# A change to a kernel

A Trainium2 kernel in Tile. Each change is traced through the code before it is run; then its result is given, and at the end why.

## The inputs

From the reference program:

~~~python
D_MODEL = 1024
BATCH = 1
SEQ = 256
DEPTH = 2
GRID_W = 64
N_GROUPS = 4
GROUP_W = D_MODEL // N_GROUPS
NA_HEADS = 4
NA_HEAD_DIM = GROUP_W // NA_HEADS
WIN_H = 8
WIN_W = 16
RWKV_HEADS = 4
RWKV_HEAD_DIM = GROUP_W // RWKV_HEADS
DECAY_LORA = 32
AAA_LORA = 32
GATE_LORA = 64
LN_X_EPS = 64e-5
POOL_GROUPS = 4
POOL_CH = GROUP_W // POOL_GROUPS
POOL_WINDOWS = (2, 4, 8, 16)
CONV_K = 3
FFN_DIM = 7 * D_MODEL // 2
N_EXPERTS = 8
TOP_K = 2
EXPERT_FFN = 7 * D_MODEL // 2
MOE_BLOCK = 256
N_DENSE = (DEPTH + 1) // 2
N_MOE = DEPTH // 2
RMS_EPS = 1e-6
RW_SHIFT_W = 3 * GROUP_W + DECAY_LORA + AAA_LORA
IN_W = 3 * GROUP_W + RW_SHIFT_W + GATE_LORA + GROUP_W + 3 * GROUP_W
kernel_name = 'hybrid_parallel_groups_encoder'
_drawn_inputs = setup_inputs
def setup_inputs(seed: int = 0) -> dict:
    key = jax.random.key(seed)
    keys = iter(jax.random.split(key, 32))
    def nrm(shape, std):
        return std * jax.random.normal(next(keys), shape, jnp.float32)
    def unif(shape, lo, hi):
        return jax.random.uniform(next(keys), shape, jnp.float32, lo, hi)
    G, L = GROUP_W, DEPTH
    return {
        'x': nrm((BATCH, SEQ, D_MODEL), 1.0),
        'c': nrm((BATCH, D_MODEL), 1.0),
        'ada_w': nrm((L, D_MODEL, 6 * D_MODEL), 0.5 * D_MODEL ** -0.5),
        'ada_b': nrm((L, 6 * D_MODEL), 0.02),
        'norm_g': 1.0 + nrm((L, 4, D_MODEL), 0.05),
        'w_in': nrm((L, D_MODEL, IN_W), D_MODEL ** -0.5),
        'w_out': nrm((L, N_GROUPS * G, D_MODEL), (N_GROUPS * G) ** -0.5),
        'na_rpb': nrm((L, NA_HEADS, 2 * WIN_H - 1, 2 * WIN_W - 1), 0.05),
        'rw_mu': unif((L, 2, RW_SHIFT_W), 0.0, 1.0),
        'rw_w0': unif((L, 2, G), -6.0, -1.0),
        'rw_w2': nrm((L, 2, DECAY_LORA, G), 0.5 * DECAY_LORA ** -0.5),
        'rw_a0': nrm((L, 2, G), 0.1),
        'rw_a2': nrm((L, 2, AAA_LORA, G), 0.5 * AAA_LORA ** -0.5),
        'rw_k_k': 0.85 + nrm((L, G), 0.05),
        'rw_k_a': 1.0 + nrm((L, G), 0.05),
        'rw_r_k': nrm((L, RWKV_HEADS, RWKV_HEAD_DIM), 0.1),
        'rw_lnx_w': 1.0 + nrm((L, G), 0.05),
        'rw_lnx_b': nrm((L, G), 0.02),
        'rw_g2': nrm((L, GATE_LORA, G), GATE_LORA ** -0.5),
        'pool_w': nrm((L, POOL_GROUPS, POOL_CH, POOL_CH), POOL_CH ** -0.5),
        'pool_scale': 1.0 + nrm((L, G), 0.1),
        'conv_w': nrm((L, CONV_K, G), CONV_K ** -0.5),
        'ffn_w1': nrm((N_DENSE, D_MODEL, FFN_DIM), D_MODEL ** -0.5),
        'ffn_w3': nrm((N_DENSE, D_MODEL, FFN_DIM), D_MODEL ** -0.5),
        'ffn_w2': nrm((N_DENSE, FFN_DIM, D_MODEL), FFN_DIM ** -0.5),
        'router_w': nrm((N_MOE, D_MODEL, N_EXPERTS), D_MODEL ** -0.5),
        'moe_w1': nrm((N_MOE, N_EXPERTS, D_MODEL, EXPERT_FFN), D_MODEL ** -0.5),
        'moe_w3': nrm((N_MOE, N_EXPERTS, D_MODEL, EXPERT_FFN), D_MODEL ** -0.5),
        'moe_w2': nrm((N_MOE, N_EXPERTS, EXPERT_FFN, D_MODEL), EXPERT_FFN ** -0.5),
    }
def setup_inputs(seed=0):
    import zlib
    import numpy as np
    out = dict(_drawn_inputs(seed))
    spreads = {}
    factors = {'na_rpb': 5.584, 'rw_w2': 4.566, 'rw_a0': 2.911, 'rw_lnx_w': 3.311, 'rw_lnx_b': 8.0}
    for name, (base, spread) in spreads.items():
        noise = np.random.default_rng([zlib.crc32(name.encode()), seed]).standard_normal(out[name].shape)
        drawn = base * np.exp(spread * noise) if base else spread * noise
        out[name] = __import__('jax').numpy.asarray(drawn.astype(out[name].dtype))
    for name, factor in factors.items():
        out[name] = (out[name] * factor).astype(out[name].dtype)
    return out
~~~

## The kernel

This version passes the check below. Parts that the changes do not touch are left out, as marked.

~~~python
from contextlib import ExitStack
import numpy as np
import concourse.bass as bass
import concourse.tile as tile
from concourse import mybir
from concourse._compat import with_exitstack
F32 = mybir.dt.float32
# ... lines 8 to 13 stand in the diff
AX = mybir.AxisListType
PSUM = bass.MemoryType.PSUM
T = 256
D = 1024
KB = D // 128
# ... lines 19 to 21 left out
NE = 8
FFN_IT = 14
EXP_IT = 7
WINDOWS = (2, 4, 8, 16)
SH_M, SC_M, GT_M, SH_F, SC_F, GT_F = range(6)
_PC = [("mu", 14), ("w0", 4), ("a0", 4), ("kk", 2), ("ka", 2), ("rk", 2), ("lnw", 2), ("lnb", 2),
       ("ps", 2), ("cw", 6), ("ng", 32), ("ab", 48)]
PCO = {}
_o = 0
for _n, _w in _PC:
    PCO[_n] = _o
# ... lines 33 to 39 stand in the diff
for _n, _w in _CST:
    CSO[_n] = (_o, _w)
    _o += _w
NCST = _o
NLV = 5
# ... lines 45 to 47 left out
def _constants():
    c = {}
    p = np.arange(128)
# ... lines 51 to 59 left out
    same = h[:, None] == h[None]
    c["m1s"] = np.concatenate([same & (s[:, None] < t2), same & (s[:, None] > t2)], axis=1) * 1.0
    c["m1i"] = np.concatenate([s[:, None] <= t, s[:, None] >= t], axis=1) * 1.0
    c["m3"] = np.concatenate([same & (t2 < s[:, None]), same & (t2 > s[:, None])], axis=1) * 1.0
    tt = np.arange(T)
    r = np.zeros((128, 2, T))
    r[:, 0] = (tt % 64 != 0)
    r[:, 1] = (tt % 64 != 63)
    c["rst"] = r.reshape(128, -1)
    pi = np.zeros((128, 2, T))
    for g, w in enumerate(WINDOWS):
        lo = np.clip(tt - w // 2, 0, T)
# ... lines 72 to 78 stand in the diff
    cs2 = np.concatenate([c["rst"], c["pinv"]], axis=1).astype(np.float32)
    lx = np.zeros((128, NLV + 1, 2, 128))
    for l in range(-1, NLV):
        b = 1 << (l + 1)
        sb, tb = s[:, None] // b, t2[None] // b
        up = (sb % 2 == 0) & (tb == sb + 1)
        dn = (sb % 2 == 1) & (tb == sb - 1)
        lx[:, l + 1, 0] = up & same
        lx[:, l + 1, 1] = dn & same
    msk = lx.reshape(128, -1).astype(np.float32)
    return cst, cs2, msk
@with_exitstack
def kernel_body(ctx, tc, x, cc, cst, cst2, msk, ada, pcol, lora, poolw, rpb, win, winl, wout,
                               ffn, router, moe, out, stop=None):
    nc = tc.nc
    pe, act, dve, pool = nc.tensor, nc.scalar, nc.vector, nc.gpsimd
    per = ctx.enter_context(tc.tile_pool(name="per", bufs=1))
    wp = ctx.enter_context(tc.tile_pool(name="wp", bufs=2))
    psum = ctx.enter_context(tc.tile_pool(name="psum", bufs=4, space=PSUM))
    def pa(name="pa"):
        return psum.tile([128, 512], F32, name=name, tag="A", bufs=4)
    def pb(name="pb"):
        return psum.tile([128, 512], F32, name=name, tag="B", bufs=4)
    cs = per.tile([128, NCST], F32, name="cs")
    mk = per.tile([128, (NLV + 1) * 256], U8, name="mk")
    xr = per.tile([128, 2, D], F32, name="xr")
    cB = per.tile([128, D], F32, name="cB")
    pcs = [per.tile([128, NPC], F32, name=f"pcs{l}") for l in range(2)]
    mods = [per.tile([128, 6, KB], F32, name=f"mods{l}") for l in range(2)]
# ... lines 108 to 127 stand in the diff
    def mm(o, a, b, start=True, stop=True):
        pe.matmul(o, a, b, start=start, stop=stop)
    def mm3(o, ah, al, bh, bl, start, stop):
        pe.matmul(o, ah, bh, start=start, stop=False)
        pe.matmul(o, ah, bl, start=False, stop=False)
        pe.matmul(o, al, bh, start=False, stop=stop)
    NR, NH = 3, 2
    xw = {"pool": None, "r": 0, "h": 0, "nr": 0, "nh": 0}
    def slot(kind, base, extra, tag, dt, name):
        xw[kind] += 1
        if xw["pool"] is not None and xw[kind] % (base + extra) >= base:
            return xw["pool"].tile([128, 2048], dt, name=name, tag="x" + tag, bufs=extra)
        return wp.tile([128, 2048], dt, name=name, tag=tag, bufs=base)
    def raw_chunk(src, w=2048):
        raw = slot("r", NR, xw["nr"], "raw", F32, "raw")
        nc.sync.dma_start(raw[:, :w], src)
        return raw
    def chunk(src, w=2048):
        raw = raw_chunk(src, w)
        hi = slot("h", NH, xw["nh"], "hi", F32R, "whi")
        xw["h"] -= 1
        lo = slot("h", NH, xw["nh"], "lo", F32R, "wlo")
        act.activation(hi[:, :w], raw[:, :w], AF.Copy)
# ... lines 151 to 164 stand in the diff
            act.activation(dst[:, hf * 512:(hf + 1) * 512], p, AF.Copy)
    def ada_chunk(l, v, ch):
        raw = raw_chunk(ada[l, v, ch])
        js = slice(2 * ch, 2 * ch + 2)
        for j in range(2):
            k = 2 * ch + j
            w = raw[:, j * D:(j + 1) * D]
            dve.tensor_tensor_reduce(w, w, cB, scale=1.0, scalar=P(l, "ab", v * KB + k), op0=OP.mult, op1=OP.add,
                                     accum_out=mods[l][:, v, k:k + 1])
# ... lines 174 to 185 left out
    def use_lnexp():
        pl = act.preload_act_table_set("natural_log_exp_and_others")
        if pin["last"] is not None:
            tc.add_manual_dep(pl.ins, pin["last"].ins.name, NOSYNC, reason="table set after its last user")
        pin["pl"] = pl
    def after_pl(i):
        if pin["pl"] is not None:
            tc.add_manual_dep(i.ins, pin["pl"].ins.name, NOSYNC, reason="table set before its first user")
            pin["pl"] = None
        return i
    def other_set(i):
        pin["last"] = i
    def rsqrt_of(dst, src, scale, eps):
        after_pl(act.activation(dst, src, AF.Ln, scale=scale, bias=eps))
        act.activation(dst, dst, AF.Exp, scale=-0.5)
    def rstd_of(parts):
        n = len(parts[0])
        ss = per.tile([128, 2, 2], F32, name="ss", tag="ss", bufs=2)
# ... lines 204 to 210 stand in the diff
            rsqrt_of(rs, rs, 1.0 / D, epsc[:, 0:1])
        else:
            rsqrt_of(rs, ss[:, :, 0], 1.0 / D, epsc[:, 0:1])
        return rs
    HALF = [slice(0, 512), slice(512, 1024)]
    def x_halves():
        return [[xr[:, tb, h] for h in HALF] for tb in range(2)]
    def h_transposed(l, w, v_sh, al):
        HH, HL = [], []
        rs = rstd_of(x_halves())
        dg = per.tile([128, 2, 128], F32, name="dg", tag="dg", bufs=1)
        for tb in range(2):
            dve.tensor_scalar(dg[:, tb, :], ident, rs[:, tb:tb + 1], None, op0=OP.mult)
        for k2 in range(KB // 2):
            p = pb("ht").rearrange("p (j t) -> p j t", j=2)
            for j in range(2):
                k = 2 * k2 + j
                for tb in range(2):
                    mm(p[:, j, tb * 128:(tb + 1) * 128], xr[:, tb, k * 128:(k + 1) * 128], dg[:, tb, :])
            hf = al("hf")
            for j in range(2):
                k = 2 * k2 + j
                act.activation(hf[:, j, :], p[:, j, :], AF.Identity, scale=gcol[l][:, w, k:k + 1],
                               bias=mods[l][:, v_sh, k:k + 1])
            hh, hl = al("hhi", F32R), al("hlo", F32R)
            dve.tensor_copy(hh, hf)
            dve.tensor_sub(hl, hf, hh.bitcast(F32))
# ... lines 238 to 244 stand in the diff
                dve.tensor_mul(y, y, gtB[:, HALF[i]])
        for tb in range(2):
# ... lines 247 to 255 stand in the diff
                return slot_(name, dt).rearrange("p (e t) -> p e t", e=2)
            def n8(name):
                return slot_(name).rearrange("p (n f) -> p n f", n=8)
            def bd4(name):
                b = slot_(name).rearrange("p (n h t) -> p n h t", n=4, h=2)
# ... lines 261 to 265 left out
            HS = [slice(0, 64), slice(64, 128)]
# ... lines 267 to 286 left out
            hh, hl = h_transposed(l, 0, SH_M, et)
# ... lines 288 to 341 left out
            def rw_prep(hp):
# ... lines 343 to 380 left out
                bc = et("bc")
# ... lines 382 to 386 left out
                for e in range(2):
                    for n, src in (("B", c4(bc)[:, e]), ("A", ar[e][:, :, 0, :]), ("K", c4(kf)[:, e]),
# ... lines 389 to 392 left out
                    yield
                st_r[hp] = dict(eP=eP, ar=ar, bc=c4(bc), B=B)
            mx = mk.rearrange("p (l e f) -> p l e f", l=NLV + 1, e=2)
            m1s = C("m1s").rearrange("p (e h t) -> p e h t", e=2, h=2)
            m1i = C("m1i").rearrange("p (e t) -> p e t", e=2)
# ... lines 398 to 405 stand in the diff
                arb = n8("arb")
                ark = n8("ark")
                X, nT, XT, ak, sB, sK, sV, Ub, Sb = [[None, None] for _ in range(9)]
                for e in range(2):
                    X[e] = v4(slot_("X"))
                    act.activation(X[e], ident[:, None, :].to_broadcast([128, 4, 128]), AF.Copy)
                    p = pb("s1").rearrange("p (c m t) -> p c m t", c=4, m=2)
                    for c in range(4):
                        mm(p[:, c], flat(B["B"][e], c), ar[e][:, c])
# ... lines 415 to 530 left out
            def out_proj(ci, y, first, last):
                yh, yl = et("yhi", F32R), et("ylo", F32R)
# ... lines 533 to 540 left out
                for tb in range(2):
                    ts = slice(tb * 128, (tb + 1) * 128)
# ... lines 543 to 548 left out
            def attention():
# ... lines 550 to 567 left out
                for tb in range(2):
                    ts = slice(tb * 128, (tb + 1) * 128)
# ... lines 570 to 617 left out
            def wide(name):
                return mp.tile([128, 2, T + 32], F32, name=name, tag="wide", bufs=3)
            def pooling():
# ... lines 621 to 632 left out
                for g, w in enumerate(WINDOWS):
                    dst = sa if g % 2 == 0 else sb
# ... lines 635 to 650 left out
            def conv():
                b_ = et("cb")
                c_ = et("cc")
                pr = wide("cpr")[:, :, 0:T + 2]
# ... lines 655 to 703 left out
            for _ in chain(fill(FILL[0]), rw_prep(0), fill(FILL[1])):
                pass
            weave(rw_core(0), 41, chain(attention(), rw_prep(1), pooling(), conv()), WV[0])
            weave(rw_core(1), 41, chain(fill(FILL[2]), outs(), fill(9)), WV[1])
            bcast_col(gtB, gcol[l][:, 1, :])
            for _ in out_proj(3, yrw, False, True):
                pass
# ... lines 711 to 718 stand in the diff
            nf = len(fillers)
            def up(it):
                g = []
                for w in range(2):
                    hi, lo = chunk(ffn[it, w])
                    hi = hi.rearrange("p (b k f) -> p b k f", b=2, k=KB)
                    lo = lo.rearrange("p (b k f) -> p b k f", b=2, k=KB)
                    p = pb(f"g{w}").rearrange("p (b t) -> p b t", b=2)
                    for b in range(2):
                        for k in range(KB):
                            mm3(p[:, b, :], hi[:, b, k, :], lo[:, b, k, :], hh[k // 2][:, k % 2, :],
                                hl[k // 2][:, k % 2, :], k == 0, k == KB - 1)
                    g.append(p)
                sg = fp.tile([128, 2, T], F32, name="sg")
                other_set(act.activation(sg, g[0], AF.Silu))
                dve.tensor_mul(sg, sg, g[1])
                ah = fp.tile([128, 2, T], F32R, name="ah")
                al = fp.tile([128, 2, T], F32R, name="al")
                split(ah, al, sg)
                return ah, al
            def down(it, ah, al):
                hi, lo = chunk(ffn[it, 2])
                hi = hi.rearrange("p (b f) -> p b f", b=2)
                lo = lo.rearrange("p (b f) -> p b f", b=2)
                for tb in range(2):
                    ts = slice(tb * 128, (tb + 1) * 128)
                    for hf in range(2):
                        for b in range(2):
                            mm3(ya[tb][hf], ah[:, b, ts], al[:, b, ts], hi[:, b, HALF[hf]], lo[:, b, HALF[hf]],
                                it == 0 and b == 0, it == FFN_IT - 1 and b == 1)
            prev = None
            done = 0
            for it in range(FFN_IT):
                a = up(it)
                if prev is not None:
                    down(it - 1, *prev)
                prev = a
                while done < nf and done * FFN_IT < (it + 1) * nf:
                    fillers[done]()
                    done += 1
            use_lnexp()
            bcast_col(gtB, gcol[l][:, 3, :])
            down(FFN_IT - 1, *prev)
# ... lines 762 to 837 stand in the diff
                    ks = slice(k * 128, (k + 1) * 128)
                    p = pa("gx").rearrange("p (m s) -> p m s", m=2)
                    for m, s in ((0, hh), (1, hl)):
                        for tb in range(2):
                            mm(p[:, m, 0:w], s[:, tb, ks], cols[:, tb, 0:w], tb == 0, tb == 1)
                    act.activation(xe[:, k, :, 0:w], p[:, :, 0:w], AF.Copy)
                return xe
            def onehot(dst, ps):
                for tb in range(2):
                    dve.tensor_scalar(dst[:, tb, :], C("iota"), ps[:, tb:tb + 1], None, op0=OP.is_equal)
            def slot_gate(oh, g, i):
                p = pa("sg")
                for tb in range(2):
                    mm(p[:, 0:1], oh[:, tb, :].bitcast(F32), g[:, tb:tb + 1], tb == 0, tb == 1)
                dve.tensor_copy(gsl[:, i:i + 1], p[:, 0:1])
            def up(src, xe, eo, it):
                so = slice(eo * 128, eo * 128 + 128)
                g = []
                for w in range(2):
                    p = pb(f"e{w}")
                    for hf in range(2):
                        hi, lo = chunk(src(it, 2 * w + hf))
                        hi = hi.rearrange("p (k f) -> p k f", k=4)
                        lo = lo.rearrange("p (k f) -> p k f", k=4)
                        for j in range(4):
                            k = 4 * hf + j
                            mm3(p, xe[:, k, 0, so], xe[:, k, 1, so], hi[:, j, :], lo[:, j, :],
# ... lines 865 to 871 stand in the diff
                p = pa("aT")
                for j in range(4):
                    pe.transpose(p[:, j * 128:(j + 1) * 128], sg[:, j * 128:(j + 1) * 128], ident)
                ah = ep.tile([128, 4, 128], F32R, name="ah")
                al = ep.tile([128, 4, 128], F32R, name="al")
                p = p.rearrange("p (j s) -> p j s", j=4)
                act.activation(ah, p, AF.Copy)
                dve.tensor_sub(al, p, ah.bitcast(F32))
                return ah, al
            def down(src, ye, ah, al, it):
                for hf in range(2):
                    hi, lo = chunk(src(it, 4 + hf))
                    hi = hi.rearrange("p (j f) -> p j f", j=2)
                    lo = lo.rearrange("p (j f) -> p j f", j=2)
                    for j in range(2):
                        jj = 2 * hf + j
                        for c in range(2):
# ... lines 889 to 895 stand in the diff
                oT = ep.tile([128, 2, 128], F32R, name="oT", bufs=1)
                act.activation(oT, po[:, 0:256].rearrange("p (b s) -> p b s", b=2), AF.Copy)
                yh = ep.tile([128, 2, 512], F32R, name="yh", bufs=1)
                yl = ep.tile([128, 2, 512], F32R, name="yl", bufs=1)
                for c in range(2):
                    act.activation(yh[:, c, :], ye[c], AF.Identity, scale=gsl[:, gi:gi + 1])
                    dve.scalar_tensor_tensor(yl[:, c, :], ye[c], gsl[:, gi:gi + 1], yh[:, c, :].bitcast(F32),
# ... lines 903 to 913 stand in the diff
            def fixed(e):
                return lambda it, i: moe[(e * EXP_IT + it) * 6 + i]
            ohs = {}
            xes = {}
            def prepare(pr):
                oh = ep.tile([128, 2, 2, 128], F32R, name="oh", tag="oh", bufs=2)
# ... lines 920 to 966 stand in the diff
                    base = nc.sync.value_load(ox[0:1, i:i + 1], min_val=0, max_val=(NE - 1) * EXP_IT * 6)
# ... lines 968 to 974 stand in the diff
                        for q, a in ((0, posm), (1, gate)):
                            dve.scalar_tensor_tensor(tmp, a[:, tb, :], 1.0, es, op0=OP.mult, op1=OP.mult,
                                                     accum_out=pe2[:, q, tb:tb + 1])
                    dve.tensor_scalar(pe2[:, 0, :], pe2[:, 0, :], -128.0, None, op0=OP.add)
                    oh = ep.tile([128, 2, 128], F32R, name="oho", tag="oh", bufs=2)
                    onehot(oh, pe2[:, 0, :])
                    slot_gate(oh, pe2[:, 1, :], NE + i)
                    xe = gather(oh, 128)
                    yo = [pa("yo0"), pa("yo1")]
                    for it in range(EXP_IT):
                        a = mid(up(src, xe, 0, it))
                        down(src, yo, *a, it)
# ... lines 987 to 995 stand in the diff
    for ch in range(4):
        ada_chunk(0, SC_M, ch)
        ada_chunk(0, SH_M, ch)
    mixer(0, [lambda v=v: ada_vec(0, v) for v in (GT_M, SC_F, SH_F)])
    if stop == 1:
        nc.sync.dma_start(out, xr)
# ... lines 1002 to 1005 left out
    if stop == 2:
        nc.sync.dma_start(out, xr)
        return
    mixer(1, [lambda v=v: ada_vec(1, v) for v in (SC_F, SH_F, GT_F)])
    if stop == 3:
# ... lines 1011 to 1017 stand in the diff
    f = np.float32
    o = {}
    o["x"] = g["x"].reshape(2, 128, D).transpose(1, 0, 2)
    o["cc"] = g["c"]
    o["cst"], o["cst2"], o["msk"] = _constants()
    o["ada"] = g["ada_w"].reshape(L, D, 6, 4, 2, 128).transpose(0, 2, 3, 5, 4, 1).reshape(L, 6, 4, 128, 2048)
    def colw(a, n):
        return a.reshape(a.shape[:-1] + (n, 128))
    pc = np.zeros((L, 128, NPC), f)
# ... lines 1027 to 1056 left out
    col = np.arange(64)
# ... lines 1058 to 1072 left out
    for i, pr in enumerate(pairs):
        if pr is None:
            wi[:, i] = w[:, :, 512:768].reshape(L, KB, 128, 256).transpose(0, 2, 1, 3).reshape(L, 128, 2048)
        else:
            wi[:, i] = np.stack([blk(pr[0]), blk(pr[1])], axis=2).reshape(L, 128, 2048)
    o["win"] = wi
    o["winl"] = blk(R0 + 768).reshape(L, 128, 1024)
    wo = g["w_out"].reshape(L, 4, 2, 128, D).transpose(0, 1, 3, 2, 4).reshape(L, 4, 128, 2048)
    o["wout"] = wo[:, [0, 2, 3, 1]]
    ff = np.zeros((FFN_IT, 3, 128, 2048), f)
    for i, n in enumerate(("ffn_w1", "ffn_w3")):
        a = g[n][0].reshape(KB, 128, FFN_IT, 2, 128)
# ... lines 1085 to 1091 stand in the diff
        mo[:, :, 2 * i:2 * i + 2] = a.transpose(0, 4, 1, 3, 2, 5).reshape(NE, EXP_IT, 2, 128, 2048)
    a = g["moe_w2"][0].reshape(NE, EXP_IT, 2, 2, 128, D)
    mo[:, :, 4:6] = a.transpose(0, 1, 2, 4, 3, 5).reshape(NE, EXP_IT, 2, 128, 2048)
    o["moe"] = mo.reshape(NE * EXP_IT * 6, 128, 2048)
    return {k: np.ascontiguousarray(v) for k, v in o.items()}
_INS = ["x", "cc", "cst", "cst2", "msk", "ada", "pcol", "lora", "poolw", "rpb", "win", "winl", "wout", "ffn",
        "router", "moe"]
# ... lines 1099 to 1116 left out
~~~

## The check

Each version is built for the chip and then run in the instruction-level simulator with its race detector on. The run must end, and the outputs must be finite and agree with the reference within bounds. A version can fail by a data race, a semaphore race, a deadlock, NaN or inf, wrong values, a read of memory that it has not written, or a refusal by the build. The simulator fills memory that was never written with NaN and refuses most reads of bytes that still belong to an earlier tile. Tile gives a tile its slot at its first write; tiles of one tag take their slots in the order in which the code first writes them, while other ready work may be reordered; a deadlock over slots is found when the kernel is built.

## Change 1, to the kernel above

~~~diff
--- before.py
+++ after.py
@@ -8,6 +8,7 @@
 F32R = mybir.dt.float32r
 U8 = mybir.dt.uint8
 I32 = mybir.dt.int32
+BF = mybir.dt.bfloat16
 U32 = mybir.dt.uint32
 AF = mybir.ActivationFunctionType
 OP = mybir.AluOpType
@@ -33,7 +34,7 @@
     _o += _w
 NPC = _o
 _CST = [("ident", 128), ("i2", 64), ("bones", 128), ("bones64", 128), ("m1s", 256), ("m1i", 128), ("m3", 256),
-        ("iota", 128), ("tris", 128),
+        ("iota", 128), ("it8", 8), ("tris", 128),
         ("ones", 128)]
 CSO = {}
 _o = 0
@@ -72,7 +73,8 @@
         hi = np.clip(tt - w // 2 + w, 0, T)
         pi[(g % 2) * 64:(g % 2) * 64 + 64, g // 2] = 1.0 / (hi - lo)
     c["pinv"] = pi.reshape(128, -1)
-    c["iota"] = np.broadcast_to(p[None], (128, 128))
+    c["iota"] = np.broadcast_to(p[None] + 1, (128, 128))
+    c["it8"] = np.broadcast_to(np.arange(8)[None], (128, 8))
     c["tris"] = (p[:, None] < p[None]) * 1.0
     c["ones"] = np.ones((128, 128))
     cst = np.concatenate([np.asarray(c[n], np.float32) for n, _ in _CST], axis=1)
@@ -108,20 +110,26 @@
     gcol = [per.tile([128, 4, KB], F32, name=f"gcol{l}") for l in range(2)]
     epsc = per.tile([128, 3], F32, name="epsc")
     gtB = per.tile([128, D], F32, name="gtB")
-    rt = per.tile([128, KB, NE], F32, name="rt")
+    rt = per.tile([128, KB * NE + 128], F32, name="rt")
+    identr = per.tile([128, 128], F32R, name="identr")
+    trisb = per.tile([128, 128], BF, name="trisb")
+    onesb = per.tile([128, 128], BF, name="onesb")
     nc.sync.dma_start(cB, bass.AP(tensor=cc.tensor, offset=cc.offset, ap=[[0, 128], [1, D]]))
     pool.dma_start(xr, x)
     act.dma_start(cs, cst)
     act.dma_start(pcs[0], pcol[0])
     pool.dma_start(pcs[1], pcol[1])
-    pool.dma_start(rt, router)
+    pool.memset(rt[:, KB * NE:], 0.0)
+    pool.dma_start(rt[:, 0:KB * NE], router)
     dve.memset(epsc[:, 0:1], RMS_EPS)
     dve.memset(epsc[:, 1:2], LN_X_EPS)
     def C(n):
         o, w = CSO[n]
         return cs[:, o:o + w]
     ident = C("ident")
-    ones = C("ones")
+    act.activation(identr, ident, AF.Copy)
+    act.activation(trisb, C("tris"), AF.Copy)
+    act.activation(onesb, C("ones"), AF.Copy)
     def P(l, n, i=0, w=1):
         return pcs[l][:, PCO[n] + i:PCO[n] + i + w]
     act.activation(cB, cB, AF.Silu)
@@ -151,14 +159,14 @@
         dve.tensor_sub(lo[:, :w], raw[:, :w], hi[:, :w].bitcast(F32))
         return hi, lo
     def extra(st, nr, nh):
-        xw.update(pool=st.enter_context(tc.tile_pool(name="xw", bufs=1)), r=0, h=0, nr=nr, nh=nh)
+        xw.update(pool=st.enter_context(tc.tile_pool(name="xw", bufs=1, reuse_waits="tile")), r=0, h=0, nr=nr, nh=nh)
         st.callback(lambda: xw.update(pool=None))
     def split(hi, lo, src):
         act.activation(hi, src, AF.Copy)
         dve.tensor_sub(lo, src, hi.bitcast(F32))
-    def bcast_col(dst, col):
+    def bcast_col(dst, col, mk_=None):
         for hf in range(2):
-            p = pb("bc")
+            p = (mk_ or pb)("bc")
             for j in range(4):
                 mm(p[:, j * 128:(j + 1) * 128],
                    col[:, 4 * hf + j:4 * hf + j + 1].to_broadcast([128, 128]), ident)
@@ -204,7 +212,7 @@
         rs = per.tile([128, 2], F32, name="rs", tag="rs", bufs=2)
         for tb in range(2):
             for i, ap in enumerate(parts[tb]):
-                j = per.tile([128, D], mybir.dt.bfloat16, name="junk", tag="junk", bufs=1)
+                j = per.tile([128, D], BF, name="junk", tag="junk", bufs=1)
                 act.activation(j[:, :ap.shape[-1]], ap, AF.Square, accum_out=ss[:, tb, i:i + 1])
         if n == 2:
             dve.tensor_add(rs, ss[:, :, 0], ss[:, :, 1])
@@ -238,7 +246,9 @@
             HH.append(hh)
             HL.append(hl)
         return HH, HL
-    def residual(ys):
+    def v4(ap):
+        return ap.rearrange("p (n f) -> p n f", n=4)
+    def residual(ys, dst=None):
         rs = rstd_of(ys)
         for tb in range(2):
             for i, y in enumerate(ys[tb]):
@@ -247,9 +257,11 @@
             for i, y in enumerate(ys[tb]):
                 xh = xr[:, tb, HALF[i]]
                 dve.scalar_tensor_tensor(xh, y, rs[:, tb:tb + 1], xh, op0=OP.mult, op1=OP.add)
+                if dst is not None:
+                    (nc.sync, act)[i].dma_start(dst[:, tb, HALF[i]], xh)
     def mixer(l, fillers):
         with ExitStack() as st:
-            mp = st.enter_context(tc.tile_pool(name=f"mix{l}", bufs=1))
+            mp = st.enter_context(tc.tile_pool(name=f"mix{l}", bufs=1, reuse_waits="tile"))
             def slot_(name, dt=F32):
                 return mp.tile([128, 512], dt, name=name, tag="s", bufs=NSLOT)
             def et(name, dt=F32):
@@ -398,8 +410,6 @@
             m3 = C("m3").rearrange("p (e f) -> p e f", e=2)
             def b4(ap):
                 return ap.to_broadcast([128, 4] + list(ap.shape[2:]))
-            def v4(ap):
-                return ap.rearrange("p (n f) -> p n f", n=4)
             def rw_core(hp):
                 R = st_r[hp]
                 ar, B, bc = R["ar"], R["B"], R["bc"]
@@ -711,8 +721,8 @@
             residual([[ya[tb, 0], ya[tb, 1]] for tb in range(2)])
     def ffn_layer(l, fillers):
         with ExitStack() as st:
-            fp = st.enter_context(tc.tile_pool(name="ffn", bufs=2))
             extra(st, 4, 2)
+            fp = st.enter_context(tc.tile_pool(name="ffn", bufs=2, reuse_waits="tile"))
             hal = lambda n, dt=F32: fp.tile([128, 2, T], dt, name=n, tag=n, bufs=2 if dt is F32 else 4)
             hh, hl = h_transposed(l, 2, SH_F, hal)
             ya = [[pa(f"yf{tb}{hf}") for hf in range(2)] for tb in range(2)]
@@ -762,76 +772,77 @@
             residual(ya)
     def moe_layer(l):
         with ExitStack() as st:
-            ep = st.enter_context(tc.tile_pool(name="moe", bufs=2))
-            one = st.enter_context(tc.tile_pool(name="moe1", bufs=1))
-            pro = ExitStack()
-            pr_ = pro.enter_context(tc.tile_pool(name="moep", bufs=1))
-            gB = pr_.tile([128, D], F32, name="gB")
-            sB = pr_.tile([128, D], F32, name="sB")
+            extra(st, 2, 1)
+            ep = st.enter_context(tc.tile_pool(name="moe", bufs=2, reuse_waits="tile"))
+            one = st.enter_context(tc.tile_pool(name="moe1", bufs=1, reuse_waits="tile"))
+            pro = ep.tile([128, 4 * D], F32, name="pro", tag="xe", bufs=2)
+            gB, sB = pro[:, 0:D], pro[:, D:2 * D]
+            hn = pro[:, 2 * D:].rearrange("p (b d) -> p b d", b=2)
+            hT = ep.tile([128, 4 * D], F32, name="hT", tag="xe", bufs=2)[:, 0:2 * D].rearrange(
+                "p (k t) -> p k t", k=KB)
             bcast_col(gB, gcol[l][:, 2, :])
             bcast_col(sB, mods[l][:, SH_F, :])
-            bcast_col(gtB, gcol[l][:, 3, :])
             hh = one.tile([128, 2, D], F32R, name="hh")
             hl = one.tile([128, 2, D], F32R, name="hl")
             rs = rstd_of(x_halves())
-            hn = pr_.tile([128, 2, D], F32, name="hn")
+            dg = per.tile([128, 2, 128], F32, name="dg", tag="dg", bufs=1)
+            for tb in range(2):
+                dve.tensor_scalar(dg[:, tb, :], ident, rs[:, tb:tb + 1], None, op0=OP.mult)
+            m8 = one.tile([128, 2, 8], F32, name="m8")
+            i8 = one.tile([128, 2, 8], U32, name="i8")
             lg = one.tile([128, 2, NE], F32, name="lg")
             for tb in range(2):
-                dve.scalar_tensor_tensor(hn[:, tb, :], xr[:, tb, :], rs[:, tb:tb + 1], gB,
-                                         op0=OP.mult, op1=OP.mult)
-                dve.tensor_add(hn[:, tb, :], hn[:, tb, :], sB)
-                pl = pa("pl")
-                hT = pr_.tile([128, KB, 128], F32, name="hT", bufs=2)
+                ts = slice(tb * 128, (tb + 1) * 128)
+                pl = pa("pl")[:, 0:128]
                 for k4 in range(2):
-                    p = pb("hT").rearrange("p (k t) -> p k t", k=4)
+                    p = v4(pb("hT"))
                     for j in range(4):
                         k = 4 * k4 + j
-                        pe.transpose(p[:, j, :], hn[:, tb, k * 128:(k + 1) * 128], ident)
-                    act.activation(hT[:, 4 * k4:4 * k4 + 4, :], p, AF.Copy)
+                        mm(p[:, j], xr[:, tb, k * 128:(k + 1) * 128], dg[:, tb, :])
+                    for j in range(4):
+                        k = 4 * k4 + j
+                        act.activation(hT[:, k, ts], p[:, j], AF.Identity, scale=gcol[l][:, 2, k:k + 1],
+                                       bias=mods[l][:, SH_F, k:k + 1])
                 for k in range(KB):
-                    mm(pl[:, 0:NE], hT[:, k, :], rt[:, k, :], k == 0, k == KB - 1)
+                    mm(pl, hT[:, k, ts], rt[:, k * NE:k * NE + 128], k == 0, k == KB - 1)
                 dve.tensor_copy(lg[:, tb, :], pl[:, 0:NE])
-                split(hh[:, tb, :], hl[:, tb, :], hn[:, tb, :])
-            pro.close()
-            extra(st, 2, 1)
-            m8 = one.tile([128, 2, 8], F32, name="m8")
-            i8 = one.tile([128, 2, 8], U32, name="i8")
-            f8 = one.tile([128, 2, 8], F32, name="f8")
-            sel = one.tile([128, 2, NE], F32, name="sel")
-            s2_ = one.tile([128, 2, NE], F32, name="s2_")
+                dve.max(m8[:, tb, :], lg[:, tb, :])
+                dve.max_index(i8[:, tb, :], m8[:, tb, :], lg[:, tb, :])
+            sel1 = one.tile([128, 2, NE], F32, name="sel1")
+            sel2 = one.tile([128, 2, NE], F32, name="sel2")
+            selb = one.tile([128, 2, NE], BF, name="selb")
             gate = one.tile([128, 2, NE], F32, name="gate")
             gw = one.tile([128, 2, 4], F32, name="gw")
             posm = one.tile([128, 2, NE], F32, name="posm")
-            it8 = C("iota")[:, 0:NE]
-            for tb in range(2):
-                dve.max(m8[:, tb, :], lg[:, tb, :])
-                dve.max_index(i8[:, tb, :], m8[:, tb, :], lg[:, tb, :])
-            dve.tensor_copy(f8, i8)
-            dve.tensor_sub(gw[:, :, 0], m8[:, :, 1], m8[:, :, 0])
-            act.activation(gw[:, :, 1], gw[:, :, 0], AF.Exp)
-            dve.tensor_scalar(gw[:, :, 2], gw[:, :, 1], 1.0, None, op0=OP.add)
-            dve.reciprocal(gw[:, :, 2], gw[:, :, 2])
-            dve.tensor_mul(gw[:, :, 3], gw[:, :, 1], gw[:, :, 2])
-            for tb in range(2):
-                dve.tensor_scalar(sel[:, tb, :], it8, f8[:, tb, 0:1], None, op0=OP.is_equal)
-                dve.tensor_scalar(s2_[:, tb, :], it8, f8[:, tb, 1:2], None, op0=OP.is_equal)
-                dve.tensor_scalar(gate[:, tb, :], sel[:, tb, :], gw[:, tb, 2:3], None, op0=OP.mult)
-                dve.scalar_tensor_tensor(gate[:, tb, :], s2_[:, tb, :], gw[:, tb, 3:4], gate[:, tb, :],
-                                         op0=OP.mult, op1=OP.add)
-            dve.tensor_add(sel, sel, s2_)
+            it8 = C("it8")
+            it28 = it8[:, None, :].to_broadcast([128, 2, NE])
+            dve.tensor_tensor(sel1, it28, i8[:, :, 0:1].to_broadcast([128, 2, NE]), op=OP.is_equal)
+            dve.tensor_tensor(sel2, it28, i8[:, :, 1:2].to_broadcast([128, 2, NE]), op=OP.is_equal)
+            dve.tensor_add(selb, sel1, sel2)
             pp = pa("pos")
-            mm(pp[:, 0:8], C("tris"), sel[:, 0, :])
-            mm(pp[:, 8:16], C("tris"), sel[:, 1, :], True, False)
-            mm(pp[:, 8:16], ones, sel[:, 0, :], False, True)
-            mm(pp[:, 16:24], ones, sel[:, 0, :], True, False)
-            mm(pp[:, 16:24], ones, sel[:, 1, :], False, True)
-            dve.scalar_tensor_tensor(posm, pp[:, 0:16].rearrange("p (b e) -> p b e", b=2), 1.0, sel,
+            mm(pp[:, 0:8], trisb, selb[:, 0, :])
+            mm(pp[:, 8:16], trisb, selb[:, 1, :], True, False)
+            mm(pp[:, 8:16], onesb, selb[:, 0, :], False, True)
+            dve.scalar_tensor_tensor(posm, pp[:, 0:16].rearrange("p (b e) -> p b e", b=2), 1.0, selb,
                                      op0=OP.add, op1=OP.mult)
-            dve.tensor_scalar(posm, posm, -1.0, None, op0=OP.add)
-            cnt = one.tile([128, 8], F32, name="cnt")
-            dve.tensor_copy(cnt, pp[:, 16:24])
             yac = one.tile([128, 2, D], F32, name="yac")
             gsl = one.tile([128, NE + 3], F32, name="gsl")
+            def natural():
+                for tb in range(2):
+                    dve.scalar_tensor_tensor(hn[:, tb, :], xr[:, tb, :], rs[:, tb:tb + 1], gB,
+                                             op0=OP.mult, op1=OP.mult)
+                    dve.tensor_add(hn[:, tb, :], hn[:, tb, :], sB)
+                    split(hh[:, tb, :], hl[:, tb, :], hn[:, tb, :])
+            def gates():
+                dve.tensor_sub(gw[:, :, 0], m8[:, :, 1], m8[:, :, 0])
+                act.activation(gw[:, :, 1], gw[:, :, 0], AF.Exp)
+                dve.tensor_scalar(gw[:, :, 2], gw[:, :, 1], 1.0, None, op0=OP.add)
+                dve.reciprocal(gw[:, :, 2], gw[:, :, 2])
+                dve.tensor_mul(gw[:, :, 3], gw[:, :, 1], gw[:, :, 2])
+                for tb in range(2):
+                    dve.tensor_scalar(gate[:, tb, :], sel1[:, tb, :], gw[:, tb, 2:3], None, op0=OP.mult)
+                    dve.scalar_tensor_tensor(gate[:, tb, :], sel2[:, tb, :], gw[:, tb, 3:4], gate[:, tb, :],
+                                             op0=OP.mult, op1=OP.add)
             def gather(cols, w):
                 xe = ep.tile([128, KB, 2, 256], F32R, name="xe", tag="xe", bufs=2)
                 for k in range(KB):
@@ -865,7 +876,7 @@
                                 k == 0, k == KB - 1)
                     g.append(p)
                 sg = ep.tile([128, 512], F32, name="sg")
-                act.activation(sg, g[0], AF.Silu)
+                other_set(act.activation(sg, g[0], AF.Silu))
                 dve.tensor_mul(sg, sg, g[1])
                 return sg
             def mid(sg):
@@ -889,7 +900,7 @@
                             cs_ = slice(c * 512, (c + 1) * 512)
                             mm3(ye[c], ah[:, jj, :], al[:, jj, :], hi[:, j, cs_], lo[:, j, cs_],
                                 it == 0 and jj == 0, it == EXP_IT - 1 and jj == 3)
-            def combine(ye, gi, oh, first):
+            def combine(ye, gi, oh, first, yf=None):
                 po = pa("ohT")
                 for tb in range(2):
                     pe.transpose(po[:, tb * 128:(tb + 1) * 128], oh[:, tb, :].bitcast(F32), ident)
@@ -903,11 +914,13 @@
                                              op0=OP.mult, op1=OP.subtract)
                 for tb in range(2):
                     for c in range(2):
-                        p = pa("cb")
-                        mm(p, oT[:, tb, :], yh[:, c, :], True, False)
+                        p = pa("cb") if yf is None else yf[tb][c]
+                        mm(p, oT[:, tb, :], yh[:, c, :], yf is None, False)
                         mm(p, oT[:, tb, :], yl[:, c, :], False, True)
-                        sl = slice(c * 512, (c + 1) * 512)
-                        if first:
+                        sl = HALF[c]
+                        if yf is not None:
+                            pass
+                        elif first:
                             act.activation(yac[:, tb, sl], p, AF.Copy)
                         else:
                             dve.tensor_add(yac[:, tb, sl], yac[:, tb, sl], p)
@@ -920,47 +933,31 @@
                 for j in range(2):
                     e = 2 * pr + j
                     onehot(oh[:, :, j, :], posm[:, :, e])
-                    slot_gate(oh[:, :, j, :], gate[:, :, e], e)
                     ohs[e] = oh[:, :, j, :]
+                if pr == 0:
+                    natural()
                 xe = gather(oh.rearrange("p b j s -> p b (j s)"), 256)
                 xes[2 * pr], xes[2 * pr + 1] = (xe, 0), (xe, 1)
-            prepare(0)
-            pend = None
-            fin = None
-            for e in range(NE):
-                for it in range(EXP_IT):
-                    sg = up(fixed(e), *xes[e], it)
-                    if pend is not None:
-                        pe_, pit, psg = pend
-                        if pit == 0:
-                            ye = [pa("ye0"), pa("ye1")]
-                        ah, al = mid(psg)
-                        down(fixed(pe_), ye, ah, al, pit)
-                        if pit == EXP_IT - 1:
-                            combine(ye, pe_, ohs[pe_], pe_ == 0)
-                    pend = (e, it, sg)
-                    if it == 4 and e % 2 == 1 and e + 1 < NE:
-                        prepare((e + 1) // 2)
-            pe_, pit, psg = pend
-            ah, al = mid(psg)
-            down(fixed(pe_), ye, ah, al, pit)
-            combine(ye, pe_, ohs[pe_], False)
-            oc = one.tile([1, 8], F32, name="oc")
-            oi = one.tile([1, 8], U32, name="oi")
-            of = one.tile([1, 8], I32, name="of")
-            ox = one.tile([1, 8], I32, name="ox")
-            oif = one.tile([1, 8], F32, name="oif")
-            dve.max(oc, cnt[0:1, :])
-            dve.max_index(oi, oc, cnt[0:1, :])
-            dve.tensor_scalar(of, oc, 128.0, None, op0=OP.is_gt)
-            dve.tensor_scalar(oif, oi, float(EXP_IT * 6), None, op0=OP.mult)
-            dve.tensor_copy(ox, oif)
-            cb8 = one.tile([128, 8], F32, name="cb8")
-            ci8 = one.tile([128, 8], U32, name="ci8")
-            cf8 = one.tile([128, 8], F32, name="cf8")
-            dve.max(cb8, cnt)
-            dve.max_index(ci8, cb8, cnt)
-            dve.tensor_copy(cf8, ci8)
+                if pr == 0:
+                    gates()
+                for e in (2 * pr, 2 * pr + 1):
+                    slot_gate(ohs[e], gate[:, :, e], e)
+            oc = one.tile([128, 8], F32, name="oc")
+            oi = one.tile([128, 8], U32, name="oi")
+            of = one.tile([128, 8], I32, name="of")
+            ox = one.tile([128, 8], I32, name="ox")
+            oif = one.tile([128, 8], F32, name="oif")
+            cnt = one.tile([128, 8], F32, name="cnt")
+            def count():
+                p = pa("cnt")
+                mm(p[:, 0:8], onesb, selb[:, 0, :], True, False)
+                mm(p[:, 0:8], onesb, selb[:, 1, :], False, True)
+                dve.tensor_copy(cnt, p[:, 0:8])
+                dve.max(oc, cnt)
+                dve.max_index(oi, oc, cnt)
+                dve.tensor_scalar(of, oc, 128.0, None, op0=OP.is_gt)
+                dve.tensor_copy(oif, oi)
+                dve.tensor_scalar(ox, oif, float(EXP_IT * 6), None, op0=OP.mult)
             def over(i):
                 ov = nc.values_load(of[0:1, i:i + 1], min_val=0, max_val=1)
                 with tc.If(ov > 0):
@@ -968,7 +965,7 @@
                     def src(it, j):
                         return moe[bass.ds(base + (it * 6 + j), 1)].rearrange("o p f -> p (o f)")
                     es = one.tile([128, NE], F32, name="es", tag="es")
-                    dve.tensor_scalar(es, it8, cf8[:, i:i + 1], None, op0=OP.is_equal)
+                    dve.tensor_scalar(es, it8, oif[:, i:i + 1], None, op0=OP.is_equal)
                     pe2 = one.tile([128, 2, 2], F32, name="pe2", tag="pe2")
                     tmp = one.tile([128, NE], F32, name="etmp", tag="etmp")
                     for tb in range(2):
@@ -987,9 +984,40 @@
                     combine(yo, NE + i, oh, False)
                     if i < 2:
                         over(i + 1)
-            over(0)
+            prepare(0)
+            count()
+            pend = None
+            for e in range(NE):
+                for it in range(EXP_IT):
+                    sg = up(fixed(e), *xes[e], it)
+                    if pend is not None:
+                        pe_, pit, psg = pend
+                        if pit == 0:
+                            ye = [pa("ye0"), pa("ye1")]
+                        ah, al = mid(psg)
+                        down(fixed(pe_), ye, ah, al, pit)
+                        if pit == EXP_IT - 1:
+                            combine(ye, pe_, ohs[pe_], pe_ == 0)
+                            if pe_ == NE - 2:
+                                over(0)
+                                fin = ep.tile([128, 2, 2, D], F32R, name="fin", tag="xe", bufs=2)
+                                for tb in range(2):
+                                    split(fin[:, 0, tb, :], fin[:, 1, tb, :], yac[:, tb, :])
+                    pend = (e, it, sg)
+                    if it == 4 and e % 2 == 1 and e + 1 < NE:
+                        prepare((e + 1) // 2)
+            pe_, pit, psg = pend
+            ah, al = mid(psg)
+            down(fixed(pe_), ye, ah, al, pit)
+            yf = [[pb(f"yo{tb}{c}") for c in range(2)] for tb in range(2)]
+            for tb in range(2):
+                for c in range(2):
+                    mm(yf[tb][c], identr, fin[:, 0, tb, HALF[c]], True, False)
+                    mm(yf[tb][c], identr, fin[:, 1, tb, HALF[c]], False, False)
+            bcast_col(gtB, gcol[l][:, 3, :], pa)
+            combine(ye, pe_, ohs[pe_], False, yf)
             use_lnexp()
-            residual([[yac[:, tb, h] for h in HALF] for tb in range(2)])
+            residual(yf, out)
     mraw = raw_chunk(msk, (NLV + 1) * 256)
     act.activation(mk, mraw[:, :(NLV + 1) * 256], AF.Copy)
     use_lnexp()
@@ -1011,7 +1039,6 @@
         nc.sync.dma_start(out, xr)
         return
     moe_layer(1)
-    nc.sync.dma_start(out, xr)
 def _pack(inp):
     g = {k: np.asarray(v) for k, v in inp.items()}
     L = 2
@@ -1085,7 +1112,7 @@
         ff[:, i] = a.transpose(2, 1, 3, 0, 4).reshape(FFN_IT, 128, 2048)
     ff[:, 2] = g["ffn_w2"][0].reshape(FFN_IT, 2, 128, D).transpose(0, 2, 1, 3).reshape(FFN_IT, 128, 2048)
     o["ffn"] = ff
-    o["router"] = g["router_w"][0].reshape(KB, 128, NE).transpose(1, 0, 2)
+    o["router"] = g["router_w"][0].reshape(KB, 128, NE).transpose(1, 0, 2).reshape(128, KB * NE)
     mo = np.zeros((NE, EXP_IT, 6, 128, 2048), f)
     for i, n in enumerate(("moe_w1", "moe_w3")):
         a = g[n][0].reshape(NE, 2, 4, 128, EXP_IT, 512)
~~~

### Trace

1. The hunks in order:
   - `BF`; constant `it8`; `iota` becomes p+1.
   - `rt` widened to 192 columns; new `identr`, `trisb`, `onesb`; `ones` dropped.
   - `reuse_waits="tile"` on pools; `bcast_col` takes a PSUM maker; `v4` hoisted; `residual` may store to `out`.
   - Pool order in `ffn_layer`.
   - MoE prologue: `pro` and `hT` in tag `xe`, transposed router input, bf16 counts, `natural()` and `gates()`.
   - `other_set` on Silu; `combine` takes `yf`.
   - `prepare` reordered; `count`; `over(0)` moved inside the expert loop; `fin`; final sum in four tag B banks.
   - Final DMA removed; router packed flat.

2. Router bytes. `pool.memset(rt[:, KB * NE:], 0.0)` writes columns 64..191 and the DMA writes 0..63. The matmul reads `rt[:, k * NE:k * NE + 128]`: k=0 reads 0..127, k=3 reads 24..151, k=7 reads 56..183. All are written. Output columns 8..127 are finite surplus, and `lg` takes only `pl[:, 0:NE]`.

3. Router input. `mm(p[:, j], xr[...k...], dg[:, tb, :])` gives feature by token, each token scaled by its rs. The activation then applies the column gain `gcol[l][:, 2, k]` and shift, which is the same value as before, transposed. The four j groups in one bank each start and stop before the next, so clearing bits harms none. `dg` is refilled from `ident` before its reads.

4. Do shifted positions match the shifted iota? `posm = (pp + 1) * selb` gives 1 for the first token of an expert and 0 for an unselected one. `iota` holds 1..128, so 0 matches nothing and 1 matches slot 0. In `over`, adding -128 turns position 128 (value 129) into 1, which is slot 0, and unselected gives -128. Both agree.

5. bf16 counts. `selb`, `trisb`, `onesb` hold only 0 and 1, and sums accumulate in FP32 PSUM, at most 256. In `pp`, columns 8:16 start and finish one group after 0:8 is complete. `selb` is an elementwise add, not an accumulation. `sel1` compares F32 with U32 0..7, and the Trainium skill's VectorE page says integers are converted and exact below 2^24.

6. Are `oif` and `ox` still right? `oif` now copies the index and `ox = oif * 42`, so index 7 gives 294 = (NE-1)\*EXP_IT\*6, inside `max_val`. `es` compares `it8` with `oif[:, i:i+1]`, written on all 128 partitions because `cnt` comes from an all-ones matmul. `count()` precedes every `over`.

7. Tag `xe` in the prologue. `pro` is 4\*1024\*4 = 16384 bytes, `hT` is the same, and a gathered tile is 8\*2\*256\*4 = 16384. First writes go `pro`, `hT`, then xe for pair 0. `hT` ends with the router matmuls, which do not need that xe. `pro` is last read in `natural()`, traced before the first `gather`. Pair 0 therefore gets a slot, and pair 1 the other.

8. First reads in `prepare(0)`: `natural()` writes `hh`, `hl` before `gather`; `gates()` writes `gate` before `slot_gate`. `gates` reads `sel1`, `sel2`, `m8`, all written. Later pairs skip both calls.

9. `over(0)` inside the loop: can tag `oh` or `xe` lock up? It runs at e=7, it=0, after `combine` of e=6. Pair 3's `oh` and `xe` are still needed by expert 7; pair 2's last readers were in expert 5, so one slot of each is free. `oho` and its `xe` at i=0 take them; `combine(yo, ...)` is the last reader of `oho`, the last `up` that of its `xe`, and both precede `over(1)`. Under strict rotation the i=1 tile would be due pair 3's slot and would wait for a combine after the `If`. Allocation here takes a slot from the free pool, so the one that i=0 freed serves i=1, then i=2. `fin` takes it after the block. No cycle follows.

10. Other tags at that point. `sg` of (7,0) is held across the block; `sg` has two slots, and `mid(up(...))` finishes each inner one before the next. `ye` for expert 7 is made only at the next trip, so `yo0`, `yo1` find A empty; with `sg`, `gx` or `aT` at most three or four are wanted, each transient one releasing. B holds `e0`, `e1` only briefly.

11. Last section of PSUM. After `down` for (7,6), `yf` takes all four B banks, and both `g` tiles of the last `up` are already consumed. A holds `ye0`, `ye1` plus two `bc` tiles; `ohT` waits for one `bc`, released by its copy into `gtB`. Nothing later needs B before `residual`.

12. Accumulation in `yf`. Trip tb=0,c=0: start with `identr` and `fin` hi, add lo, then in `combine` two matmuls with start False and the last stop True. Each `yf` owns a bank, so, as the Trainium skill's PSUM page states, no other group's first matmul clears its bits. The result is yac plus expert 7. `fin` is split after `over(0)`, so overflow terms are included, and the order of additions is immaterial. Expert 7 overflow was also added there from `hh`, independently of the fixed pass.

13. `residual(yf, out)`: the square and multiply read PSUM F32. The multiply has one PSUM input and writes 4-byte words; the `scalar_tensor_tensor` has one PSUM tensor and `xh` in SBUF. `gtB` is filled beforehand through A. Four stores cover tb 0,1 and both halves of `out`, each after its `xh`. The removed whole-tensor DMA leaves nothing unwritten.

14. Space at MoE, in bytes. `per`: cs 5920, mk 1536, xr 8192, cB 4096, gtB 4096, pcs 960, mods 384, gcol 256, rt 768, identr 512, bf16 pair 512, junk 2048, dg 1024, under 200 small: about 30500. `wp` 7\*8192 = 57344; `xw` 4\*8192 = 32768. `ep`: xe 32768, oh 4096, sg 4096, ah and al 8192, oT 1024, yh and yl 8192 = 58368. `one`: 24576 plus about 1200. The sum is about 204800, against roughly 208 KiB = 212992. It fits by about 8 KB. In the mixer growth is near 1.6 KB and `NSLOT` is not printed, so no total forms there.

15. Tables. Silu is now recorded with `other_set`, so the last `use_lnexp()` is held behind it. Exp in `gates` may share time with Silu, but the ScalarE page says the back end places a load before any activation needing one.

16. Weighing: values, coverage and groups agree. The riskiest new access is the nested `over` tiles while pair 3's are held; the `combine` ending i=0 before `over(1)` frees the slot they need. What remains uncertain is mixer space and the effect of `reuse_waits`, neither shown to fail. The forecast is a pass.

Verdict before the run: it passes the check (chance of passing: 77 in 100).

### Result

The version deadlocked.

~~~text
DeadlockException: Deadlock detected!
Tile oho_13146 (needed by I-13127, BassTileConditionalBlock from kernel.py::963) is waiting for a slot of tag 'oh' of pool 'moe' (bufs=2); only 1 of that tag's slots is held (by oh_11775), but this control-flow block can't start until as many are free as its body uses.
If the tiles on a line above must be live at the same time, raise bufs= for their tag or give some of them another tag.
  line 1139, in kernel: with _tile.TileContext(nc) as tc:
~~~

## Trying a fix

The message says that I-13127, the conditional block from line 963, needs free `oh` slots for its whole body before it starts. `over(0)` nests `over(1)` and `over(2)`, so its body writes three `oho` tiles and wants both slots of bufs=2. At e=7, it=0, `oh_11775` holds one; it is most likely pair 3's, kept for expert 7's `combine`. Step 9 counted single slots from a free pool. The moved `over(0)` set this off. Pair 3's `xe` and the `sg` from `up` are held there in the same way. One repair is to supply a point where no such tile is live. Draining the pipeline after expert 5's `combine`, running `over(0)`, and only then preparing pair 3 does so and keeps `fin` and `yf`; extra tags for `oh`, `xe` and `sg` would exceed the estimated spare space.

~~~diff
--- before.py
+++ after.py
@@ -989,4 +989,12 @@
             pend = None
             for e in range(NE):
+                if e == NE - 2:
+                    pe_, pit, psg = pend
+                    ah, al = mid(psg)
+                    down(fixed(pe_), ye, ah, al, pit)
+                    combine(ye, pe_, ohs[pe_], False)
+                    pend = None
+                    over(0)
+                    prepare(e // 2)
                 for it in range(EXP_IT):
                     sg = up(fixed(e), *xes[e], it)
@@ -1000,10 +1008,9 @@
                             combine(ye, pe_, ohs[pe_], pe_ == 0)
                             if pe_ == NE - 2:
-                                over(0)
                                 fin = ep.tile([128, 2, 2, D], F32R, name="fin", tag="xe", bufs=2)
                                 for tb in range(2):
                                     split(fin[:, 0, tb, :], fin[:, 1, tb, :], yac[:, tb, :])
                     pend = (e, it, sg)
-                    if it == 4 and e % 2 == 1 and e + 1 < NE:
+                    if it == 4 and e % 2 == 1 and e + 1 < NE - 2:
                         prepare((e + 1) // 2)
             pe_, pit, psg = pend
~~~

After expert 5's `combine`, no `oh`, `xe`, `sg`, `ye` or B tile is needed by later code, so the block can take every slot. `yac` already holds experts 0 to 5, and `fin` is still split after expert 6. No buffer is added. Remaining risks are faults hidden behind the deadlock: `reuse_waits="tile"` around a block with fixed work after it, the comparison with `i8`, or the new PSUM tail. A pass is more likely than not. Chance of passing: 76 in 100.

The patched version passed the check.

The run confirms that the build no longer deadlocks and the outputs pass; the patched version was not run on a chip. The patch cures the fault for the check. It gives up the overlap of expert 5's last `mid`, `down` and `combine` with expert 6's first `up`, and pair 3's early `prepare`. The move also clears pair 3's `xe` and the held `sg`; no run tested those holds alone.

## Why change 1 failed

The message states the rule that decides the case: a control-flow block starts only when as many slots of a tag are free as its body uses.

Expert 7's `combine`, the last reader of pair 3's `oh`, could not simply be ordered first. Its `pe.transpose` reads of `oh` write `ohT`, a tag A tile that the code first writes after the tag A tiles of the block's body; its adds into `yf` come after the `identr` matmuls that read `fin`, and `fin` is split from `yac`, which the body's `combine` writes.

Before the change, `over(0)` followed expert 7's `combine`, so no pair was held.

On a chip. The build stops while the instructions are being ordered, so no program exists and nothing reaches a chip.

On a chip. The build stops while the instructions are being ordered, so no program exists and nothing reaches a chip.

The trace in hindsight. Step 9 reached the place and closed it wrongly: "the one that i=0 freed serves i=1, then i=2". It assumed that slots are taken and released one by one inside the block. It left out that the block can't start until as many slots are free as its body uses. The code showed `oho` in a recursive body, `bufs=2`, and `ohs[7]` read after the block.

Step 10 applied the same assumption to `sg`: "`mid(up(...))` finishes each inner one before the next". `sg` of (7,0) is held across the block while the body makes further `sg` tiles, and pair 3's `xe` is in the same position. The message lists only `oh`; that these would block too is likely, not run. The patched version has neither hold, since `over(0)` runs before pair 3 is prepared and before expert 6's first `up`.

Step 16 repeats the error of step 9: the `combine` ending i=0 does not free a slot that lets the block start.

The large byte counts in step 14 recount correctly. The small tiles of `one` come to under 900 bytes rather than about 1200, which does not change its conclusion.

To carry over. When a conditional block moves to a point where tiles are still held, count, per tag of which the block uses only tiles first written in it, the slots that its whole body uses, nested blocks included and never more than the tag's `bufs`, against the slots free before it starts. Then check whether each holder's last reader, or last write if that comes later, depends on the block, for instance by data or by the order in which tiles of one tag are first written.
